# A change to a kernel

A Trainium2 kernel in raw Bass. Each change is traced through the code before it is run; then its result is given, and at the end why.

## The inputs

From the reference program:

~~~python
D_MODEL = 1024
BATCH = 1
SEQ = 512
DEPTH = 1
CHUNK = 64
N_LEFT_CHUNKS = 8
BAND = (N_LEFT_CHUNKS + 1) * CHUNK
D_MIX = D_MODEL
D_ATTN = D_MIX // 2
HEAD_DIM = 64
N_HEADS = D_ATTN // HEAD_DIM
D_POOL = D_MIX - D_ATTN
POOL_WINDOWS = (2, 4, 8, 16)
N_POOL_GROUPS = len(POOL_WINDOWS)
POOL_GROUP_DIM = D_POOL // N_POOL_GROUPS
REL_CLIP = 128
N_REL = 2 * REL_CLIP + 1
D_FF = 2816
D_IN = 3 * D_ATTN + D_POOL
EPS = 1e-6
NEG_INF = -1e30
N_DIFF_HEADS = 4
DIFF_HEAD_DIM = 64
DIFF_V_DIM = 2 * DIFF_HEAD_DIM
DIFF_WIDTH = N_DIFF_HEADS * DIFF_V_DIM
N_MLSTM_HEADS = 4
MLSTM_QK_DIM = 64
MLSTM_V_DIM = 128
MLSTM_WIDTH = N_MLSTM_HEADS * MLSTM_V_DIM
MIX_WIDTH = DIFF_WIDTH + MLSTM_WIDTH
CONV_WIDTH = 4
Q_BLOCK = 128
D_FF_2 = 4 * D_MODEL
ROPE_THETA = 10000.0
IN_WIDTH = sum(IN_SIZES)
IN_OFFSETS = tuple(int(o) for o in np.cumsum(IN_SIZES)[:-1])
CONV_CH = 2 * N_MLSTM_HEADS * MLSTM_QK_DIM
_drawn_inputs = setup_inputs
def setup_inputs(seed=0):
    out = dict(first_inputs(seed))
    for name, value in second_inputs(seed + 1).items():
        if name != "x":
            out[name + "_2"] = value
    return out
def setup_inputs(seed=0):
    import zlib
    import numpy as np
    out = dict(_drawn_inputs(seed))
    spreads = {}
    factors = {'q_norm': 4.405, 'k_norm': 4.821, 'conv_b_2': 8.0, 'b_igate_2': 8.0, 'lambda_k2_2': 6.17}
    for name, (base, spread) in spreads.items():
        noise = np.random.default_rng([zlib.crc32(name.encode()), seed]).standard_normal(out[name].shape)
        drawn = base * np.exp(spread * noise) if base else spread * noise
        out[name] = __import__('jax').numpy.asarray(drawn.astype(out[name].dtype))
    for name, factor in factors.items():
        out[name] = (out[name] * factor).astype(out[name].dtype)
    return out
~~~

## The kernel

This version passes the check below. Parts that the changes do not touch are left out, as marked.

~~~python
from contextlib import ExitStack
import numpy as np
import concourse.bass as bass
from concourse import mybir
ALU = mybir.AluOpType
ACT = mybir.ActivationFunctionType
F32 = mybir.dt.float32
F32R = mybir.dt.float32r
P = 128
S = 512
TT = S // P
D = 1024
# ... lines 13 to 30 left out
C_IDENT, C_FLIP, C_SWAP, C_HSUM, C_ONES, C_MASKT, C_CAUSAL = (128 * i for i in range(7))
C_HROW = 7 * 128
C_COS, C_SIN = C_HROW, C_HROW + 512
C_SEL4 = C_HROW + 1024
C_POOL = C_SEL4 + 512
C_ALL = C_POOL + 64
def shape_constants():
# ... lines 38 to 42 left out
    c[partner, C_SWAP + p] = 1.0
# ... lines 44 to 69 left out
BLK, NBLK = numbered([
# ... lines 71 to 73 left out
    ("gate", 1), ("dqk", 8), ("dv", 4), ("mqk", 4), ("mv", 4), ("mo", 4), ("out2", 8),
    ("f3_up0", HALF), ("f3_dn0", 2 * DT), ("f3_up1", HALF), ("f3_dn1", 2 * DT)])
RES, NRES = numbered([
# ... lines 77 to 79 left out
    ("gate", 1), ("dqk", 8), ("dv", 4), ("mqk", 4), ("mv", 4), ("mo", 4), ("out2", 8),
# ... lines 81 to 94 left out
def build(nc, t):
    with ExitStack() as ctx:
        def sb(name, shape, dt=F32, stack=ctx):
            return stack.enter_context(nc.sbuf_tensor(name, shape, dt))
        def sem(name):
            return ctx.enter_context(nc.semaphore(name))
# ... lines 101 to 104 left out
        over = []
        for r in range(3):
            with ExitStack() as s:
                over.append(sb(f"region{r}_f32", [P, 16, S], F32, s))
# ... lines 109 to 115 left out
        const = sb("const", [P, C_ALL])
# ... lines 117 to 148 left out
        rel_back = sb("rel_back", [HEADS, REL_ROW])
        with ExitStack() as s:
            ff_z = sb("ff_z", [P, 2, S], F32, s)
            ff_t = sb("ff_t", [P, 2, S], F32, s)
            with ExitStack() as s2:
                ff_u = sb("ff_u", [P, 2, S], F32, s2)
                ff_s = sb("ff_s", [P, 2, S], F32, s2)
                y_tmp = sb("y_tmp", [P, 2, S], F32, s2)
            with ExitStack() as s2:
                f3_rest = sb("f3_rest", [P, DT, S], F32R, s2)
        with ExitStack() as s:
            u_pad = sb("u_pad", [P, 4, PAD + S], F32, s)
            win = sb("win", [P, 2, PAD + S], F32, s)
            with ExitStack() as s2:
                head_sq = sb("head_sq", [P, 2, S], F32, s2)
                head_select = sb("head_select", [P, 2 * S], F32R, s2)
                head_rows = sb("head_rows", [P, S], F32R, s2)
            with ExitStack() as s2:
                a_s = sb("a_s", [P, 2, S], F32, s2)
                a_p = sb("a_p", [P, 3, S], F32, s2)
                bias = sb("bias", [P, 4, S], F32, s2)
                a_min = sb("a_min", [P, 4 * HEADS], F32, s2)
                a_sum = sb("a_sum", [P, 4 * HEADS], F32, s2)
                a_rec = sb("a_rec", [P, 4 * HEADS], F32, s2)
                a_full, a_bc = sq, sq_sum
        with ExitStack() as s:
            max_rows = sb("max_rows", [P, S], F32R, s)
            rstd_rows = sb("rstd_rows", [P, S], F32R, s)
            select4 = sb("select4", [P, TT * P], F32R, s)
            gate_col = sb("gate_col", [P, 2, TT, MH], F32, s)
            a_col, comb_col = gate_col[:, 0, :, :], gate_col[:, 1, :, :]
            floor_col = sb("floor_col", [P, TT, MH], F32, s)
            m_ss = sb("m_ss", [P, MH * TT], F32, s)
            m_dn = sb("m_dn", [P, MH * TT], F32, s)
            m_fac = sb("m_fac", [P, MH * TT], F32, s)
            with ExitStack() as s2:
# ... lines 185 to 191 stand in the diff
                d_mask = sq_sum[:, 0, :]
                d_min = sb("d_min", [P, 32], F32, s2)
                d_sum = sb("d_sum", [P, 32], F32, s2)
                d_rec = sb("d_rec", [P, 32], F32, s2)
                d_lam = sb("d_lam", [P, 16], F32, s2)
                c_acc = sb("c_acc", [P, 4, S], F32, s2)
            with ExitStack() as s2:
                m_e = sb("m_e", [P, 3, S], F32, s2)
                m_dm = sb("m_dm", [P, 2, TT, P], F32, s2)
                m_num = sb("m_num", [P, MH, 2, 2 * MV], F32, s2)
                m_tok = sb("m_tok", [P, 2, TT, P], F32, s2)
                m_sqs = sq[:].rearrange("p a (b n) -> p (a b) n", n=P)
                m_full = m_e
                d_full = m_tok[:].rearrange("p a b n -> p a (b n)")
        x_tok = over[2][:, 0:8, :].rearrange("p a b -> p (a b)").rearrange("p (t d) -> p t d", t=TT)
        qk_raw = over[2][:, 8:16, :]
        by_token = lambda a: a.rearrange("p a b -> p (a b)").rearrange("p (t d) -> p t d", t=TT)
        mixed = by_token(over[2][:, 0:8, :])
        x_turn = by_token(over[2][:, 8:16, :])
        x_rows = by_token(x[:, 0:8, :])
        post_row = const[:, C_COS:C_COS + D]
        square_row = sq[:].rearrange("p a b -> p (a b)")
        out_row = sq_sum[:].rearrange("p a b -> p (a b)")
        def x_bank(n):
            return bank[2 + n % 6]
        def f3_half(t, c):
            return over[1][:, (12 if c else 4) + t, :]
        def f3_out(t, c):
            return over[1][:, (8 if c else 0) + t, :]
        def f3_in(k):
            return (part[1][:, k, :], part[1][:, 8 + k, :]) if k < 4 else (f3_rest[:, k - 4, :], f3_rest[:, k, :])
        def out2_bank(c, t):
            return bank[(6, 7, 1, 0)[t] if c else t]
        def f3_bank(c, t):
            return bank[(RES["f3_dn0"] + t) % BANKS if c else 4 + t]
        o_diff = over[1][:, 4:8, :]
# ... lines 228 to 230 left out
        plain = over[2][:, 8:13, :].rearrange("p a b -> p (a b)").rearrange("p (b n) -> p b n", n=P)
# ... lines 232 to 239 left out
        mv_plain = over[2][:].rearrange("p a b -> p (a b)")[:, 0:TT * MH * MV].rearrange("p (k h c) -> p k h c", k=TT, h=MH)
        def weight_of(u):
            return over[2][:, 8 + u % WSLOTS, 0:S - u % TT * P]
        def num_bank(h, j):
            return (6, 7, 1)[(2 * h + j // 2) % 3]
        bank = [ctx.enter_context(nc.psum_tensor(f"bank{i}", [P, S], F32)) for i in range(8)]
# ... lines 246 to 253 left out
        acc_ready, acc_free = sem("acc_ready"), sem("acc_free")
# ... lines 255 to 269 left out
        w_dram = {n: t[n][0] for n in ("ffn1_w_gate", "ffn1_w_up", "ffn1_w_down", "w_in", "w_out",
                                       "ffn2_w_gate", "ffn2_w_up", "ffn2_w_down", "w_in_2", "w_out_2",
                                       "w_up_2", "w_down_2")}
        w_dram = {n: a.rearrange("(k p) n -> p k n", p=P) for n, a in w_dram.items()}
        CI = lambda c, n=P, rows=P: const[0:rows, c:c + n]
# ... lines 275 to 280 left out
        def free_bank(pe, r, it=None, step=0):
# ... lines 282 to 286 left out
        def block_ready(pe, b, it=None, step=0):
# ... lines 288 to 296 left out
        def w_tiles(b, width=P):
            hi, lo = w_high[b % RING], w_low[b % RING]
            return (hi[:].rearrange("p (k n) -> p k n", n=width), lo[:].rearrange("p (k n) -> p k n", n=width))
        def fetch(sp, b, src, it=None, step=0, width=P):
            if it is not None:
                sp.wait_ge(w_used, it * step + (b - RING + 1))
            elif b >= RING:
                sp.wait_ge(w_used, b - RING + 1)
            dst = w_raw[b % RING][:].rearrange("p (k n) -> p k n", n=width)
            nk = src.shape[1]
            sp.dma_start(dst[:, 0:nk, :], src).then_inc(landed[b % RING], 16)
        def sp_up(sp, name, mats, ht0, tiles):
            per = RING // len(mats)
            def turn(it):
                q = 0
                for j in range(per):
                    for m in mats:
# ... lines 314 to 317 left out
                        if it is None:
                            src = w_dram[m][:, :, (ht0 + j) * P:(ht0 + j + 1) * P]
                        else:
                            src = w_dram[m][:, :, bass.ds(it * (per * P) + (ht0 + j) * P, P)]
                        fetch(sp, b, src, it, RING)
                        q += 1
            first = 1 if BLK[name] == 0 else 0
            if first:
                turn(None)
                sp.dma_start(const[:, P:C_ALL], t["const"][:, P:C_ALL]).then_inc(const_in, 16)
            with sp.Fori(first, tiles // per) as it:
                turn(it)
        def sp_down(sp, name, m, k0, nk):
            pieces = [(min(k, k0 + nk - 8), 8) for k in range(k0, k0 + nk, 8)]
            per = RING // len(pieces)
            with sp.Fori(0, DT // per) as it:
                q = 0
                for j in range(per):
                    for k, n in pieces:
                        fetch(sp, BLK[name] + q, w_dram[m][:, k:k + n, bass.ds(it * (per * P) + j * P, P)], it, RING)
                        q += 1
        def sp_cols(sp, name, m, tiles, col0):
            for j in range(tiles):
                fetch(sp, BLK[name] + j, w_dram[m][:, :, col0 + j * P:col0 + (j + 1) * P])
        def sp_rows(sp, name, m, col0):
            for j in range(4):
                fetch(sp, BLK[name] + j, w_dram[m][:, 2 * j:2 * j + 2, col0:col0 + S], width=S)
        def sp_half(sp, name, m, c, k0, blocks):
            for j in range(blocks):
                fetch(sp, BLK[name] + blocks * c + j, w_dram[m][:, k0 + 2 * j:k0 + 2 * j + 2, c * S:(c + 1) * S], width=S)
        out_stored, x_spilled, y_final = sem("out_stored"), sem("x_spilled"), sem("out_part_ready")
        x_returned = [sem(f"x_returned{c}") for c in range(4)]
        x_spill = nc.dram_tensor("x_spill", [P, TT, D], F32).ap()
        rel_pad_dram = nc.dram_tensor("rel_padded_rows", [HEADS, REL_ROW], F32).ap()
        rel_rep_dram = nc.dram_tensor("rel_repeated_rows", [P, HEADS * REL_ROW], F32).ap()
        y_sq, h_stat, h_std, h_rec, h_bc, qk_full_ready = (sem(n) for n in (
            "head_sq_ready", "head_stat_added", "head_std_ready", "head_rstd_ready", "head_bc_ready",
            "qk_full_ready"))
        h_turned, h_rows_hi, h_rows_lo = sem("head_rstd_turned"), sem("head_rows_hi"), sem("head_rows_lo")
        e_rturned, e_rows_hi, e_rows_lo = sem("d_rstd_turned"), sem("d_rows_hi"), sem("d_rows_lo")
        select_made, select4_made = sem("head_select_made"), sem("select4_made")
        a_score, a_biased, a_exp, a_turned, a_thi, a_tlo, a_weighed, a_ohi, a_olo = (sem(n) for n in (
            "scores_ready", "scores_biased", "exp_ready", "probs_turned", "turned_hi",
            "turned_lo", "values_weighed", "head_out_hi", "head_out_lo"))
        a_recip, a_spread, a_spread_out, a_normed = sem("sums_inverted"), sem("inverses_spread"), sem("inverses_copied"), sem("head_out_normed")
        far_copied = sem("far_copied")
        pool_done, pd_hi, pd_lo = sem("pooled"), sem("pooled_hi"), sem("pooled_lo")
        x_scaled = sem("x_scaled")
        g_abs, g_exp, g_ln, g_rows, g_turn, g_cols = (sem(n) for n in (
            "gate_abs", "gate_exp", "gate_ln", "gate_rows_ready", "gate_turned", "gate_cols_ready"))
        rope_in_sem = sem("rope_tables_in")
        rows_filled = sem("rows_filled")
        tables_scaled = sem("rope_tables_scaled")
        r_perm, r_cos = sem("rope_swapped"), sem("rope_cos_ready")
        r_full = sem("rope_ready")
        e_score, e_biased, e_exp, e_prob, e_turned, e_kept, e_out, e_sq, e_copied, e_stat, e_var, e_std, e_rec, e_bc, e_full, e_hi, e_lo = (
            sem("d_" + n) for n in ("scores_ready", "scores_masked", "exp_ready", "probs_ready", "probs_turned",
                                    "turned_kept", "out_ready", "sq_ready", "out_copied", "stat_added",
                                    "variance_ready", "std_ready", "rstd_ready", "bc_ready", "normed", "normed_hi", "normed_lo"))
        c_sum, c_tanh, c_act, c_hi, c_lo, mo_tanh = (sem(n) for n in (
            "conv_ready", "conv_tanh", "conv_silu", "conv_hi", "conv_lo", "gate_o_tanh"))
        mv_ready = sem("mv_ready")
        m_bc, m_score, m_diag, m_exp, m_prod, m_pv, m_floor, m_nsq, m_ncp, m_var, m_std, m_scaled, m_turned, m_norm, m_hi, m_lo = (
            sem("m_" + n) for n in ("rows_spread", "scores_ready", "diag_ready", "exp_ready", "weights_ready", "values_added", "floor_ready", "num_sq_ready",
                                    "num_copied", "variance_ready", "std_ready", "num_scaled", "num_turned",
                                    "normed", "normed_hi", "normed_lo"))
        block = ctx.enter_context(nc.Block())
        @block.sync
        def _(sp):
            sp.dma_start(const[:, 0:P], t["const"][:, 0:P]).then_inc(ident_in, 16)
            for c in range(4):
                cols = slice(2 * P * c, 2 * P * (c + 1))
                sp.dma_start(x_tok[:, :, cols], t["x"][0].rearrange("(t p) d -> p t d", p=P)[:, :, cols]).then_inc(x_in[c], 16)
                if c == 0:
                    fetch(sp, 0, w_dram["ffn1_w_gate"][:, :, 0:P])
            fetch(sp, 1, w_dram["ffn1_w_up"][:, :, 0:P])
            sp_up(sp, "f1_up0", ("ffn1_w_gate", "ffn1_w_up"), 0, HALF)
            sp_down(sp, "f1_dn0", "ffn1_w_down", 0, HALF)
            sp_up(sp, "f1_up1", ("ffn1_w_gate", "ffn1_w_up"), HALF, FT - HALF)
            sp_down(sp, "f1_dn1", "ffn1_w_down", HALF, FT - HALF)
            sp_cols(sp, "qk", "w_in", 8, 0)
            sp_rows(sp, "v", "w_in", S * 2)
            for j in range(4):
                fetch(sp, BLK["u"] + j, w_dram["w_in"][:, :, 3 * S + (3 - j) * P:3 * S + (4 - j) * P])
            fetch(sp, BLK["poolw"], t["pool_w"][0].rearrange("g c d -> c g d"))
            sp_cols(sp, "out1", "w_out", 8, 0)
            sp.wait_ge(qk_full_ready, 8)
            sp.dma_start(const[:, C_COS:C_COS + 2 * S], t["const"][:, C_ALL:]).then_inc(rope_in_sem, 16)
            sp_up(sp, "f2_up0", ("ffn2_w_gate", "ffn2_w_up"), 0, HALF)
            sp_down(sp, "f2_dn0", "ffn2_w_down", 0, HALF)
            sp_up(sp, "f2_up1", ("ffn2_w_gate", "ffn2_w_up"), HALF, FT - HALF)
            sp_down(sp, "f2_dn1", "ffn2_w_down", HALF, FT - HALF)
            b = BLK["gate"]
            sp.wait_ge(w_used, b - RING + 1)
            gw = w_raw[b % RING][:].rearrange("p (k n) -> p k n", n=P)
# ... lines 413 to 420 stand in the diff
                src = t[name][0].copy()
                return bass.AP(src.tensor, src.offset, [[0, P], [1, D]])
            sp.wait_ge(r_full, 8)
            sp.dma_start(post_row, row("norm_mix_post_2")).then_inc(rows_in, 16)
            sp_cols(sp, "mo", "w_in_2", 4, 2560)
            sp_half(sp, "out2", "w_out_2", 0, 0, 4)
            sp.wait_ge(e_biased, 8 * DH)
            sp.dma_start(out_row, row("norm_mlp_post_2")).then_inc(rows_in, 16)
            sp_half(sp, "out2", "w_out_2", 1, 0, 4)
            sp_up(sp, "f3_up0", ("w_up_2",), 0, HALF)
            for c in range(2):
                sp_half(sp, "f3_dn0", "w_down_2", c, 0, 8)
            sp_up(sp, "f3_up1", ("w_up_2",), HALF, HALF)
            for c in range(2):
                sp_half(sp, "f3_dn1", "w_down_2", c, HALF, 8)
            for i in range(2 * TT):
                t_, c = i // 2, 1 - i % 2
                sp.wait_ge(y_final, i + 1)
                sp.dma_start(t["out"][0][t_ * P:(t_ + 1) * P, c * S:(c + 1) * S],
                             x_rows[:, t_, c * S:(c + 1) * S]).then_inc(out_stored, 16)
            sp.wait_ge(out_stored, 16 * 2 * TT)
        SMALL = []
        @block.scalar
        def _(act):
            def load(dst, src):
                SMALL.append(1)
                with nc.allow_non_contiguous_dma("small vectors, once"):
                    act.dma_start(dst, src).then_inc(small_in, 16)
            def column(v):
                return v.rearrange("(n p) -> p n", p=P)
            act.dma_start(rel_rows[:], t["rel_bias"][0]).then_inc(rel_in, 16)
            with nc.allow_non_contiguous_dma("small vectors, once"):
                act.dma_start(gains[:, 0, :], column(t[GAINS[0]][0])).then_inc(gain_in, 16)
            smalls = [(gains[:, i + 1, :], column(t[n][0])) for i, n in enumerate(GAINS[1:])]
            smalls += [(qk_gain[64 * half:64 * half + 64, i:i + 1], t[n].rearrange("a d -> d a"))
                       for i, n in enumerate(("q_norm", "k_norm")) for half in range(2)]
            smalls += [(pool_gain[:], column(t["pool_scale"][0]))]
# ... lines 458 to 570 left out
            def ffn(f, hid):
# ... lines 572 to 574 left out
                def each(n):
                    if f == 1 and n == 0:
                        act.wait_ge(small_in, 16 * len(SMALL))
                        act.wait_ge(const_in, 16)
                        act.copy(ones_r[:], CI(C_ONES)).then_inc(ev_hi, 1)
# ... lines 580 to 590 left out
            def bias_load(h):
                if h >= 4:
                    act.wait_ge(a_biased, 2 * TT * (h // 2 - 1))
                for row0, width in ((0, 192), (64, 256)):
                    at = REL_ROW * h + P - 1 - row0
                    first = rel_rep_dram[row0:row0 + 1, at:at + 1].copy()
                    skew = bass.AP(first.tensor, first.offset, [[HEADS * REL_ROW - 1, 64], [1, width]])
                    act.dma_start(bias[row0:row0 + 64, h % 4, 256:256 + width], skew).then_inc(bias_in[h % 4], 16)
# ... lines 599 to 604 left out
            for i in range(8):
# ... lines 606 to 608 left out
                if i == 3:
                    act.copy(head_select[:], const[:, C_HROW:C_HROW + 2 * S]).then_inc(select_made, 1)
# ... lines 611 to 700 left out
            split_hi(BLK["dqk"] + AHEAD)
            act.copy(select4[:], const[:, C_SEL4:C_SEL4 + TT * P]).then_inc(select4_made, 1)
# ... lines 703 to 712 left out
            def rope_in(i):
                act.wait_ge(acc_ready, RES["dqk"] + i + 1)
                if i >= 4:
                    act.wait_ge(r_full, i - 3)
                act.activation(rope_y[:, i % 4, :], bank[(RES["dqk"] + i) % BANKS][:], ACT.Copy,
                               scale=-0.125 if i < 4 else 1.0).then_inc(acc_free, 1)
            for i in range(8):
                if i > 0:
                    split_hi(BLK["dqk"] + i + AHEAD)
# ... lines 722 to 724 left out
            for i in range(6, 8):
# ... lines 726 to 728 left out
                split_hi(BLK["dv"] + i - 6 + AHEAD)
            for i in range(2, 4):
                split_hi(BLK["dv"] + i + AHEAD)
            for i in range(TT):
                act.wait_ge(acc_ready, RES["dv"] + i + 1)
                act.activation(over[2][:, i, :], bank[(RES["dv"] + i) % BANKS][:], ACT.Identity,
# ... lines 735 to 913 left out
        def _(dve):
            chained = [0]
            def link(ins):
                chained[0] += 1
                ins.then_inc(v1, 1)
                dve.wait_ge(v1, chained[0])
# ... lines 920 to 995 left out
            def add_half(n, acc):
                dve.scalar_tensor_tensor(x[:, n, :], acc[:], 0.5, x[:, n, :], ALU.mult, ALU.add).then_inc(acc_free, 1)
# ... lines 998 to 1013 left out
            def pad_rows():
# ... lines 1015 to 1022 left out
                for s_ in range(4):
                    link(dve.memset(bias[0:64, s_, 448:512], BIG))
                    ins = dve.memset(bias[:, s_, 0:256], 0.0)
                ins.then_inc(bias_cleared, 1)
            def small_products():
# ... lines 1028 to 1032 left out
                link(dve.tensor_scalar(qk_gain[:, 0:1], qk_gain[:, 0:1], -0.125, None, ALU.mult))
                link(dve.tensor_scalar(diff_gain[:], diff_gain[:], 1.0 - LAM_INIT, None, ALU.mult))
                link(dve.tensor_scalar(mlstm_gain[:], mlstm_gain[:], 0.5, None, ALU.mult))
            def lam_finish():
                dve.wait_ge(ev_hi, 3)
                link(dve.tensor_tensor(neg_lam[:], lam_ex[:, 1:2], lam_ex[:, 0:1], ALU.subtract))
                link(dve.tensor_scalar(neg_lam[:], neg_lam[:], -LAM_INIT, None, ALU.add))
            def ffn(f, hid):
# ... lines 1041 to 1050 left out
                def two(n, acc):
                    dve.scalar_tensor_tensor(y_tmp[:, n % 2, :], acc[:], 0.5, x[:, n, :], ALU.mult, ALU.add).then_inc(acc_free, 1)
# ... lines 1053 to 1068 left out
            dve.tensor_copy(head_rows[:], const[:, C_HROW:C_HROW + S]).then_inc(select_made, 1)
# ... lines 1070 to 1076 left out
            for i in range(8):
# ... lines 1078 to 1080 left out
                dve.scalar_tensor_tensor(over[1][:, i, :], qk_raw[:, i, :], qk_gain[:, i // 4:i // 4 + 1],
                                         bank[6 + i % 2][:], ALU.mult, ALU.mult).then_inc(qk_full_ready, 1)
            for i in range(TT):
                acc = result(RES["v"] + i)
                dve.tensor_scalar(over[2][:, i, :], acc[:], r_col[:, i:i + 1], None, ALU.mult).then_inc(acc_free, 1)
            def a_min_of(u):
# ... lines 1087 to 1093 left out
                dve.tensor_tensor_reduce(out=a_s[:, u % 2, 0:n], in0=bank[4 + u % 2][:, 0:n],
                                         in1=bias[:, h % 4, S - n:S], scale=1.0, scalar=3e38, op0=ALU.add,
# ... lines 1096 to 1162 left out
            for n in range(DT):
                acc = result(RES["out1"] + n)
                dve.tensor_tensor(x[:, n, :], acc[:], x[:, n, :], ALU.add).then_inc(acc_free, 1)
# ... lines 1166 to 1169 left out
            split_lo(BLK["dqk"] + AHEAD)
            for rows in (max_rows, rstd_rows):
                ins = dve.tensor_copy(rows[:], const[:, C_SEL4:C_SEL4 + S])
            ins.then_inc(rows_filled, 1)
            dve.wait_ge(std_ready, SPREAD["m2"] + 1)
            link(dve.reciprocal(r_col[:, 0:TT], std_col[:, 0:TT]))
            link(dve.tensor_tensor(r_col[:, 2 * TT:3 * TT], r_col[:, 0:TT], r_col[:, 0:TT], ALU.mult))
            dve.tensor_tensor(r_col[:, 3 * TT:4 * TT], bank[4][:, TT:2 * TT], r_col[:, 2 * TT:3 * TT], ALU.mult).then_inc(rcol_ready, 1)
            dve.wait_ge(std_ready, SPREAD["m2"] + 2)
            link(dve.reciprocal(r_col[:, 2 * TT:3 * TT], std_col[:, TT:2 * TT]))
            dve.tensor_tensor(r_col[:, TT:2 * TT], r_col[:, 0:TT], r_col[:, 2 * TT:3 * TT], ALU.mult).then_inc(recip_ready, 1)
            dve.wait_ge(rstd_ready, SPREAD["m2"] + 1)
            acc = result(RES["gate"])
            i_raw, f_raw = scan[:, 3, :], scan[:, 1, :]
            dve.tensor_tensor(i_raw, acc[0:MH, :], rstd[0:MH, :], ALU.mult)
            dve.tensor_tensor(f_raw, acc[32:32 + MH, :], rstd[32:32 + MH, :], ALU.mult).then_inc(acc_free, 1)
            dve.wait_ge(acc_free, RES["gate"] + 1)
            link(dve.tensor_scalar(scan[:, 0, :], f_raw, gate_b[0:MH, 1:2], 0.0, ALU.add, ALU.min))
            logf, f_sum, a_row, m_row = scan[:, 0, :], scan[:, 1, :], scan[:, 2, :], scan[:, 0, :]
            def gate_rows(part_):
                if part_ == 0:
                    dve.wait_ge(g_ln, 1)
                    dve.wait_ge(rows_filled, 1)
                    link(dve.tensor_tensor(logf, logf, scan[:, 2, :], ALU.subtract))
                    link(dve.tensor_tensor_scan(f_sum, logf, const[0:MH, C_SEL4:C_SEL4 + S], 0.0, ALU.add, ALU.min))
                if part_ == 1:
                    link(dve.scalar_tensor_tensor(a_row, i_raw, gate_b[0:MH, 0:1], f_sum, ALU.add, ALU.subtract))
                    link(dve.tensor_tensor_scan(m_row, a_row, a_row, 0.0, ALU.max, ALU.max))
                if part_ == 2:
                    link(dve.tensor_scalar(max_rows[0:MH, :], m_row, -1.0, None, ALU.mult))
                    link(dve.scalar_tensor_tensor(max_rows[32:32 + MH, :], m_row, -1.0, max_rows[0:MH, :].bitcast(F32), ALU.mult, ALU.subtract))
                if part_ == 3:
                    dve.tensor_tensor(f_sum, f_sum, m_row, ALU.add).then_inc(g_rows, 1)
            dve.wait_ge(rope_in_sem, 16)
            tables = const[:, C_COS:C_COS + 2 * S].rearrange("p (a n) -> p a n", a=2)
            dve.tensor_tensor(tables, tables, rstd[:].rearrange("p (a n) -> p a n", a=1).broadcast_to([P, 2, S]),
# ... lines 1206 to 1215 stand in the diff
                if i >= 2:
                    rope_sum(i - 2)
                if i >= 2:
                    gate_rows(i - 2)
            for i in range(6, 8):
                rope_sum(i)
                split_lo(BLK["dv"] + i - 6 + AHEAD)
            split_lo(BLK["dv"] + 2 + AHEAD)
            dve.wait_ge(g_turn, 1)
            dve.tensor_copy(gate_col[:].rearrange("p r t h -> p (r t h)"), bank[5][:, 0:2 * TT * MH]).then_inc(g_cols, 1)
            split_lo(BLK["dv"] + 3 + AHEAD)
            link(dve.memset(d_mask[:, 0:S - P], 0.0))
            link(dve.tensor_copy(d_mask[:, S - P:], CI(C_CAUSAL)))
            def d_min_of(u):
                n = (u // 2 % TT + 1) * P
                dve.wait_ge(e_score, u + 1)
                if u >= 2:
                    dve.wait_ge(e_exp, u - 1)
                dve.tensor_tensor_reduce(out=d_s[:, u % 2, 0:n], in0=bank[4 + u % 2][:, 0:n],
                                         in1=d_mask[:, S - n:S], scale=1.0, scalar=3e38, op0=ALU.add,
                                         op1=ALU.min, accum_out=d_min[:, u:u + 1]).then_inc(e_biased, 1)
            def d_combine(w):
                n = (w % TT + 1) * P
                p0, p1 = d_p[:, 2 * w % 6, 0:n], d_p[:, 2 * w % 6 + 1, 0:n]
                dve.wait_ge(e_exp, 2 * w + 2)
                link(dve.reciprocal(d_rec[:, w:w + 1], d_sum[:, 2 * w + 1:2 * w + 2]))
                link(dve.scalar_tensor_tensor(d_lam[:, w % 16:w % 16 + 1], d_sum[:, 2 * w:2 * w + 1], neg_lam[:], d_rec[:, w:w + 1],
                                              ALU.mult, ALU.mult))
                dve.scalar_tensor_tensor(p0, p1, d_lam[:, w % 16:w % 16 + 1], p0, ALU.mult, ALU.add).then_inc(e_prob, 1)
            def convolve(i):
                o, y = c_acc[:, i, :], mqk_raw[:, i, :]
                link(dve.tensor_scalar(o, y, conv_w[:, CONV - 1, i:i + 1], conv_b[:, i:i + 1], ALU.mult, ALU.add))
                for back in range(1, CONV):
                    ins = dve.scalar_tensor_tensor(o[:, back:], y[:, 0:S - back], conv_w[:, CONV - 1 - back, i:i + 1], o[:, back:], ALU.mult, ALU.add)
                    if back < CONV - 1:
                        link(ins)
                ins.then_inc(c_sum, 1)
            def m_diag_of(h):
# ... lines 1254 to 1256 left out
                dve.tensor_tensor(m_dm[:, h % 2, :, :], bank[0][:].rearrange("p (k n) -> p k n", n=P),
                                  const[:, C_MASKT:C_MASKT + P].rearrange("p (a n) -> p a n", a=1).broadcast_to([P, TT, P]),
                                  ALU.add).then_inc(m_diag, 1)
# ... lines 1260 to 1269 left out
            def conv_silu(i):
                dve.wait_ge(c_tanh, i + 1)
                dve.scalar_tensor_tensor(c_acc[:, i, :], mqk_raw[:, i, :], 1.0, c_acc[:, i, :], ALU.add, ALU.mult).then_inc(c_act, 1)
# ... lines 1273 to 1315 left out
            for u in range(MH * TT + 4):
# ... lines 1317 to 1324 left out
                if u == 1:
# ... lines 1326 to 1328 left out
                    link(dve.scalar_tensor_tensor(by_token(head_rstd), first, EPS, first, ALU.mult, ALU.mult))
                    dve.scalar_tensor_tensor(head_std[:, 0:TT * DH], bank[2][:, 0:TT * DH], 1.0 / P, head_rstd[:, 0:TT * DH],
                                             ALU.mult, ALU.add).then_inc(e_var, 1)
# ... lines 1332 to 1350 left out
            link(dve.scalar_tensor_tensor(per_head(m_dn[:]), per_head(den), -1.0, floor, ALU.mult, ALU.max))
            link(dve.tensor_tensor(m_dn[:], m_dn[:], den, ALU.max))
            link(dve.tensor_tensor(m_dn[:], m_dn[:], m_dn[:], ALU.mult))
            dve.wait_ge(m_nsq, MH * TT)
            dve.scalar_tensor_tensor(m_dn[:], m_dn[:], EPS, m_ss[:], ALU.mult, ALU.add).then_inc(m_var, 1)
            dve.wait_ge(m_std, 1)
            link(dve.reciprocal(m_fac[:], m_dn[:]))
# ... lines 1358 to 1363 left out
            def m_gated(h):
# ... lines 1365 to 1368 left out
                dve.scalar_tensor_tensor(m_full[:, h % 2, :], gate_o[:, h, :], 1.0, bank[4 + h % 2][:],
                                         ALU.add, ALU.mult).then_inc(m_norm, 1)
# ... lines 1371 to 1389 left out
            def mix_scale(t_):
                mix_gained(1, t_)
                dve.wait_ge(token_std, TOKEN_STD["mix"] + t_ + 1)
                link(dve.reciprocal(mix_r[:, t_:t_ + 1], mix_std[:, t_:t_ + 1]))
                if t_ >= 2:
                    dve.wait_ge(p_turned, t_ - 1)
                dve.tensor_scalar(mix_ident[:, t_ % 2, :], CI(C_IDENT), mix_r[:, t_:t_ + 1], None, ALU.mult).then_inc(p_ident, 1)
# ... lines 1397 to 1405 left out
            dve.tensor_scalar(mix_ss[:, 0, :], mix_ss[:, 0, :], EPS, None, ALU.add).then_inc(q_ready, 1)
# ... lines 1407 to 1417 left out
            def x_add(t_):
                dve.wait_ge(p_turned, t_ + 1)
                dve.scalar_tensor_tensor(x_rows[:, t_, :], mixed[:, t_, :], mix_r[:, t_:t_ + 1], x_rows[:, t_, :],
                                         ALU.mult, ALU.add).then_inc(x_new, 1)
# ... lines 1422 to 1436 left out
            link(dve.tensor_scalar(pre_ss[:], pre_ss[:], EPS, None, ALU.add))
            link(dve.reciprocal(pre_q[:, 0, :], pre_ss[:]))
            dve.tensor_tensor(pre_q[:, 1, :], pre_q[:, 0, :], pre_q[:, 0, :], ALU.mult).then_inc(q_ready, 1)
            up("f3_up1", part[0], False)
            def out_sum(c, t_):
                acc = f3_acc("f3_dn1", c, t_)
                dve.tensor_tensor(f3_half(t_, c), acc[:], f3_half(t_, c), ALU.add).then_inc(o_sum, 1)
# ... lines 1444 to 1447 left out
            def out_final(c, t_):
                dve.scalar_tensor_tensor(x_rows[:, t_, c * S:(c + 1) * S], f3_out(t_, c), out_r[:, t_:t_ + 1],
                                         x_rows[:, t_, c * S:(c + 1) * S], ALU.mult, ALU.add).then_inc(y_final, 1)
# ... lines 1451 to 1459 left out
            link(dve.tensor_tensor(out_ss[:, 0, :], out_ss[:, 0, :], pre_q[:, 1, :], ALU.mult))
            dve.tensor_scalar(out_ss[:, 0, :], out_ss[:, 0, :], EPS, None, ALU.add).then_inc(q_ready, 1)
            for t_ in range(TT):
# ... lines 1463 to 1465 left out
                link(dve.reciprocal(out_r[:, t_:t_ + 1], out_std[:, t_:t_ + 1]))
# ... lines 1467 to 1470 left out
        def _(pool):
            stepped = [0]
            def link(ins):
                stepped[0] += 1
                ins.then_inc(pool_step, 1)
                pool.wait_ge(pool_step, stepped[0])
            def add_square(i, which, first):
# ... lines 1478 to 1480 left out
                else:
                    pool.wait_ge(sq_added, i)
                    pool.tensor_tensor(sq_sum[:, which, :], sq_sum[:, which, :], sq[:, i % 2, :], ALU.add).then_inc(sq_added, 1)
# ... lines 1484 to 1489 left out
            for j in range(4):
# ... lines 1491 to 1494 left out
                for k in range(g + 1):
                    dst = win[:, k % 2, :]
                    link(pool.tensor_tensor(dst[:, PAD:], src[:, PAD:], src[:, PAD - 2 ** k:PAD - 2 ** k + S], ALU.add))
                    src = dst
                link(pool.tensor_tensor(src[:, PAD:2 * PAD], src[:, PAD:2 * PAD], const[:, C_POOL + 16 * g:C_POOL + 16 * (g + 1)], ALU.mult))
                link(pool.tensor_scalar(src[:, PAD:], src[:, PAD:], 0.5 ** (g + 1), None, ALU.mult))
# ... lines 1501 to 1508 left out
            for i in range(8):
                pool.wait_ge(acc_free, RES["dqk"] + i + 1)
                if i >= 2:
                    pool.wait_ge(r_full, i - 1)
                pool.tensor_tensor(rope_c[:, i % 2, :], rope_y[:, i % 4, :], const[:, C_COS:C_COS + S], ALU.mult).then_inc(r_cos, 1)
        @block.tensor
        def _(pe):
# ... lines 1516 to 1519 left out
            def norm_stat(name, sums=1):
                pe.wait_ge(sq_added, SQ[name] + DT * sums)
                for s_ in range(sums):
                    for i in range(TT):
                        mm = pe.matmul(bank[4][:, s_ * TT + i:s_ * TT + i + 1], sq_sum[:, s_, i * P:(i + 1) * P],
                                       const[:, C_ONES:C_ONES + 1], start=True, stop=True)
                mm.then_inc(stat_ready, 1)
            def norm_spread(name):
# ... lines 1528 to 1534 left out
                for i in range(TT):
                    mm = pe.matmul(bank[5][:, i * P:(i + 1) * P], r_col[:, col + i:col + i + 1].broadcast_to([P, P]), CI(C_IDENT),
# ... lines 1537 to 1627 left out
            for n in range(DT):
# ... lines 1629 to 1632 left out
                for i in range(TT):
                    mm = pe.transpose(x_bank(n)[:, i * P:(i + 1) * P], x_tok[:, i, n * P:(n + 1) * P], CI(C_IDENT))
                mm.then_inc(x_turned, 1)
            def lam_sum():
                pe.wait_ge(lam_made, 1)
                pe.matmul(bank[5][:, 0:2], const[0:64, C_ONES:C_ONES + P], lam_pr[0:64, :], start=True, stop=True).then_inc(lam_summed, 1)
# ... lines 1639 to 1647 left out
            def head_stat(i):
                pe.wait_ge(y_sq, i + 1)
                for t_ in range(TT):
                    c = 2 * HEADS * t_ + 2 * i
                    mm = pe.matmul(bank[4][:, c:c + 2], head_sq[:, i % 2, t_ * P:(t_ + 1) * P], const[:, C_HSUM:C_HSUM + 2],
                                   start=True, stop=True)
                mm.then_inc(h_stat, 1)
            def turn_rstd(dst, n, ready, done):
                pe.wait_ge(ready, 1)
                for t_ in range(TT):
                    mm = pe.transpose(dst[0:n, t_ * P:(t_ + 1) * P], head_rstd[:, n * t_:n * (t_ + 1)], CI(C_IDENT))
# ... lines 1659 to 1695 left out
            def a_scores(w):
                p, q = divmod(w, TT)
                n = (q + 1) * P
                for c in range(2):
# ... lines 1700 to 1704 left out
                    pe.matmul(bank[4 + c][:, 0:n], over[1][rows_, p, q * P:(q + 1) * P], over[1][rows_, 4 + p, 0:n],
                              start=True, stop=True).then_inc(a_score, 1)
            def a_weigh(p, k):
# ... lines 1708 to 1712 left out
                for c in range(2):
                    pe.matmul(bank[p % 2][64 * c:64 * (c + 1), k * P:], over[2][:, k, P * p + 64 * c:P * p + 64 * (c + 1)],
                              plain_keys(c, k), start=k == 0, stop=k == TT - 1).then_inc(a_weighed, 1)
            def a_weigh_cols(p, q0, q1):
# ... lines 1717 to 1720 left out
                for k in range(q1):
                    for c in range(2):
                        mm = pe.matmul(bank[p % 2][64 * c:64 * (c + 1), max(k, q0) * P:q1 * P],
                                       over[2][:, k, P * p + 64 * c:P * p + 64 * (c + 1)], plain_keys(c, k, max(k, q0), q1),
# ... lines 1725 to 1739 left out
            def a_turn(w):
                q = w % TT
                for c in range(2):
# ... lines 1743 to 1746 left out
                    for k in range(q + 1):
                        place = k if c == 0 else q - k
                        mm = pe.transpose(bank[6 + c][:, place * P:(place + 1) * P], a_p[:, u % 3, k * P:(k + 1) * P], CI(C_IDENT))
                    mm.then_inc(a_turned, 1)
            def a_spread_sums(p):
# ... lines 1752 to 1754 left out
                for q in range(TT):
                    for c in range(2):
                        at = 8 * p + TT * c + q
                        mm = pe.matmul(bank[2][64 * c:64 * (c + 1), q * P:(q + 1) * P], a_rec[:, at:at + 1].broadcast_to([P, 64]),
                                       CI(C_IDENT), start=True, stop=True)
                mm.then_inc(a_spread, 1)
            def d_turn(w):
# ... lines 1762 to 1765 left out
                for k in range(q + 1):
                    place = k if h % 2 == 0 else q - k
                    mm = pe.transpose(bank[6 + w % 2][:, place * P:(place + 1) * P], d_p[:, 2 * w % 6, k * P:(k + 1) * P], CI(C_IDENT))
                mm.then_inc(e_turned, 1)
            def d_weigh(h, k):
# ... lines 1771 to 1774 left out
                mm = pe.matmul(bank[h % 2][:, k * P:], over[2][:, k, P * h:P * (h + 1)], plain_keys(h % 2, k), start=k == 0, stop=k == TT - 1)
                if k == TT - 1:
                    mm.then_inc(e_out, 1)
            pe.wait_ge(h_rows_lo, 1)
            side_steps("u", 0, DT, x_in1, 5)
            pe.wait_ge(acc_free, RES["v"] + TT)
            pe.wait_ge(qk_full_ready, 8)
            fill = (2, 2, 2, 2, 2, 2, 2, 1, 1, 2, 2, 1, 1, 2, 0, 0)
            for w in range(2 * HEADS):
                p, q = divmod(w, TT)
                a_scores(w)
                if w >= 5:
                    a_weigh((w - 5) // TT, (w - 5) % TT)
                if w >= 1:
                    a_turn(w - 1)
                side_steps("u", DT + sum(fill[:w]), DT + sum(fill[:w + 1]), x_in1)
                if w >= 5 and q == 1:
                    a_spread_sums(p - 1)
            a_weigh(2, TT - 1)
            pool_product(0)
            a_weigh_cols(3, 0, TT - 1)
            a_turn(2 * HEADS - 1)
            a_spread_sums(3)
            pool_product(1)
            pool_product(2)
            a_weigh_cols(3, TT - 1, TT)
            pool_product(3)
            def mixed_in(k):
                if k == 7:
                    pe.wait_ge(a_normed, 3)
                if k >= 4:
                    pe.wait_ge(acc_free, RES["poolw"] + 8 - k)
                else:
                    pe.wait_ge(a_olo, 4)
            columns("out1", 8, lambda k: parts(1, k if k < 4 else 11 - k), need=mixed_in, order=(7, 6, 5, 4, 0, 1, 2, 3))
            ffn(2, 0, 1)
            x_in2 = lambda k: parts(0, k)
            block_ready(pe, BLK["gate"])
# ... lines 1813 to 1823 stand in the diff
                    pe.wait_ge(x_new, X_NEW["f2"] + DT)
                    pe.wait_ge(rstd_ready, SPREAD["m2"] + 1)
                if g >= 2:
                    pe.wait_ge(x_kept, g - 1)
                for j in range(4):
# ... lines 1829 to 1842 stand in the diff
                    pe.wait_ge(g_rows, 1)
                    pe.wait_ge(x_kept, 2 * TT)
                    for row, place in ((2, 0), (1, TT)):
                        for i in range(TT):
                            mm = pe.transpose(bank[5][:, (place + i) * MH:(place + i + 1) * MH], scan[:, row, i * P:(i + 1) * P],
                                              const[0:MH, C_IDENT:C_IDENT + MH])
                    mm.then_inc(g_turn, 1)
            values("dv", 0, after_dv)
            def d_scores(u):
                w, c = divmod(u, 2)
                h, q = divmod(w, TT)
                n, rows_ = (q + 1) * P, slice(64 * c, 64 * c + 64)
                if u >= 2:
                    pe.wait_ge(e_biased, u - 1)
                pe.matmul(bank[4 + u % 2][:, 0:n], over[1][rows_, h, q * P:(q + 1) * P], over[1][rows_, 4 + h, 0:n],
                          start=True, stop=True).then_inc(e_score, 1)
            def head_sums(dst, h, squares):
                for t_ in range(TT):
                    mm = pe.matmul(dst[:, MH * t_ + h:MH * t_ + h + 1], squares[:, t_ * P:(t_ + 1) * P], const[:, C_ONES:C_ONES + 1],
                                   start=True, stop=True)
                return mm
            def spread4(dst, h, rows):
                return pe.matmul(dst[:], select4[:, P * h:P * (h + 1)], rows[:], start=True, stop=True)
            def d_stat(h):
                pe.wait_ge(e_sq, h + 1)
                head_sums(bank[2], h, sq[:, h % 2, :]).then_inc(e_stat, 1)
            def m_spread_max(h):
                if h == 0:
                    pe.wait_ge(e_copied, 3)
                else:
                    pe.wait_ge(m_exp, TT * h)
                spread4(bank[0], h, max_rows).then_inc(m_bc, 1)
            def m_scores(u):
                h, k = divmod(u, TT)
                rows_ = slice(64 * (h % 2), 64 * (h % 2) + 64)
                qt, kt = h // 2, 2 + h // 2
# ... lines 1879 to 1922 left out
            pe.wait_ge(r_full, 8)
            pe.wait_ge(g_cols, 1)
            for w in range(4 * DH + 8):
                if w < 4 * DH:
                    d_scores(2 * w)
                    d_scores(2 * w + 1)
                    if w == 0:
                        pe.wait_ge(acc_free, RES["dv"] + TT)
# ... lines 1931 to 1968 left out
            def m_turn(h):
# ... lines 1970 to 1974 left out
                for t_ in range(TT):
                    mm = pe.transpose(bank[4 + h % 2][:, t_ * P:(t_ + 1) * P], m_tok[:, h % 2, t_, :], CI(C_IDENT))
# ... lines 1977 to 1991 left out
            def turn_mixed(t_):
# ... lines 1993 to 1998 left out
                for n in range(DT):
                    pe.matmul(where(n), x_rows[:, t_, n * P:(n + 1) * P], CI(C_IDENT), start=n % 4 == 0, stop=False)
# ... lines 2001 to 2092 left out
_INS = ["x", "ffn1_norm", "ffn1_w_gate", "ffn1_w_up", "ffn1_w_down", "mix_norm", "w_in", "q_norm", "k_norm", "rel_bias",
        "pool_w", "pool_scale", "w_out", "ffn2_norm", "ffn2_w_gate", "ffn2_w_up", "ffn2_w_down", "final_norm",
        "norm_mix_pre_2", "w_in_2", "conv_w_2", "conv_b_2", "b_igate_2", "b_fgate_2", "lambda_q1_2", "lambda_k1_2",
        "lambda_q2_2", "lambda_k2_2", "diff_norm_2", "mlstm_norm_2", "w_out_2", "norm_mix_post_2", "norm_mlp_pre_2",
        "w_up_2", "w_down_2", "norm_mlp_post_2"]
def kernel(**inputs):
# ... lines 2099 to 2102 left out
    for name in _INS + ["const"]:
        a = shape_constants() if name == "const" else np.ascontiguousarray(inputs[name])
# ... lines 2105 to 2110 left out
~~~

## The check

Each version is built for the chip and then run in the instruction-level simulator with its race detector on. The run must end, and the outputs must be finite and agree with the reference within bounds. A version can fail by a data race, a semaphore race, a deadlock, NaN or inf, wrong values, a read of memory that it has not written, or a refusal by the build. The simulator fills memory that was never written with NaN and refuses most reads of bytes that still belong to an earlier tile.

## Change 1, to the kernel above

~~~diff
--- before.py
+++ after.py
@@ -185,7 +185,7 @@
                 scan = sb("scan", [MH, 4, S], F32, s2)
                 rope_y = sb("rope_y", [P, 4, S], F32, s2)
                 rope_c = sb("rope_c", [P, 2, S], F32, s2)
-                rope_s = sb("rope_s", [P, 2, S], F32, s2)
+                rope_w = sb("rope_w", [P, 2, S], F32, s2)
             with ExitStack() as s2:
                 d_s = sb("d_s", [P, 2, S], F32, s2)
                 d_p = sb("d_p", [P, 6, S], F32, s2)
@@ -413,8 +413,20 @@
             with nc.allow_non_contiguous_dma("eight columns of w_in_2"):
                 sp.dma_start(gw[:, :, 0:MH], w_dram["w_in_2"][:, :, 3072:3076]).then_inc(landed[b % RING], 16)
                 sp.dma_start(gw[:, :, 32:32 + MH], w_dram["w_in_2"][:, :, 3076:3080]).then_inc(gate_in, 16)
-            sp_cols(sp, "dqk", "w_in_2", 8, 0)
-            sp_rows(sp, "dv", "w_in_2", 1024)
+            def swap_halves(i):
+                sp.wait_ge(acc_free, RES["dqk"] + i + 1)
+                if i >= 2:
+                    sp.wait_ge(r_full, i - 1)
+                for p0 in range(0, P, 32):
+                    p1 = p0 ^ 32
+                    sp.dma_start(rope_w[p0:p0 + 32, i % 2, :], rope_y[p1:p1 + 32, i % 4, :]).then_inc(r_perm, 16)
+            for j in range(8):
+                fetch(sp, BLK["dqk"] + j, w_dram["w_in_2"][:, :, j * P:(j + 1) * P])
+                if j >= 4:
+                    swap_halves(j - 4)
+            for j in range(4):
+                fetch(sp, BLK["dv"] + j, w_dram["w_in_2"][:, 2 * j:2 * j + 2, 1024:1024 + S], width=S)
+                swap_halves(4 + j)
             sp_cols(sp, "mqk", "w_in_2", 4, 1536)
             sp_rows(sp, "mv", "w_in_2", 2048)
             def row(name):
@@ -1206,10 +1218,10 @@
                               ALU.mult).then_inc(tables_scaled, 1)
             dve.wait_ge(tables_scaled, 1)
             def rope_sum(i):
-                dve.wait_ge(r_perm, i + 1)
-                link(dve.tensor_tensor(rope_s[:, i % 2, :], bank[6 + i % 2][:], const[:, C_SIN:C_SIN + S], ALU.mult))
+                dve.wait_ge(r_perm, 64 * (i + 1))
+                link(dve.tensor_tensor(rope_w[:, i % 2, :], rope_w[:, i % 2, :], const[:, C_SIN:C_SIN + S], ALU.mult))
                 dve.wait_ge(r_cos, i + 1)
-                dve.tensor_tensor(over[1][:, i, :], rope_c[:, i % 2, :], rope_s[:, i % 2, :], ALU.add).then_inc(r_full, 1)
+                dve.tensor_tensor(over[1][:, i, :], rope_c[:, i % 2, :], rope_w[:, i % 2, :], ALU.add).then_inc(r_full, 1)
             for i in range(8):
                 if i > 0:
                     split_lo(BLK["dqk"] + i + AHEAD)
@@ -1813,11 +1825,6 @@
             free_bank(pe, RES["gate"])
             finish(tile(BLK["gate"], RES["gate"], x_in2, need=lambda k: pe.wait_ge(xt_lo, GEN["m2"] + k + 1), m=36))
             norm_stat("m2", 2)
-            def swap_halves(i):
-                pe.wait_ge(acc_free, RES["dqk"] + i + 1)
-                if i >= 2:
-                    pe.wait_ge(r_full, i - 1)
-                pe.matmul(bank[6 + i % 2][:], CI(C_SWAP), rope_y[:, i % 4, :], start=True, stop=True).then_inc(r_perm, 1)
             def turn_x(g):
                 t_, half = divmod(g, 2)
                 if g == 0:
@@ -1829,14 +1836,10 @@
                     mm = pe.transpose(bank[4 + half][:, j * P:(j + 1) * P], x[:, 4 * half + j, t_ * P:(t_ + 1) * P], CI(C_IDENT))
                 mm.then_inc(x_turned, 1)
             def after_dqk(i):
-                if i >= 3:
-                    swap_halves(i - 3)
                 if i >= 2:
                     turn_x(i - 2)
             columns("dqk", 8, x_in2, after_dqk, need=lambda k: norm_spread("m2") if k == 6 else None)
             def after_dv(j):
-                for i in ((5, ), (6,), (7,), (), (), (), (), ())[j]:
-                    swap_halves(i)
                 if j < 2:
                     turn_x(6 + j)
                 if j == 2:
~~~

### Trace

1. The diff in order.
 - Hunk 1 renames `rope_s` to `rope_w`, with the same [P, 2, S] F32 shape and the same place in its stack.
 - Hunk 2 unrolls `sp_cols` for "dqk" and `sp_rows` for "dv" on the sync queue. It mixes in `swap_halves(0..7)`, each four SBUF-to-SBUF DMAs from `rope_y` slot i % 4 into `rope_w` slot i % 2. Each DMA adds 16 to `r_perm`.
 - Hunk 3 changes the Vector wait to 64 * (i + 1), multiplies `rope_w` in place by the sine table and adds from `rope_w`.
 - Hunk 4 removes the matmul form of `swap_halves`, which wrote banks 6 and 7.
 - Hunk 5 removes its calls from `after_dqk` and `after_dv`.

2. Space and names. The rename keeps the byte count, and no printed line still names `rope_s`. `rope_y` and `rope_w` are both F32, so no cast is asked of a sync-issued DMA, and both ends are SBUF. Each piece is 32 partitions of a contiguous 2 KiB row, starting at 0, 32, 64 or 96, so the descriptor count is tiny. Nothing there refuses the build.

3. Permutation. For p0 = 0, 32, 64, 96, `p1 = p0 ^ 32` gives 32, 0, 96, 64. That exchanges the halves of each 64-wide head. The old product used `C_SWAP`, filled by `c[partner, C_SWAP + p] = 1.0`. The definition of `partner` is left out, but `DIFF_HEAD_DIM` of 64 has half width 32, which agrees. The entries are all +1.0, so the sign lives in the sine table and a plain copy can stand in. All 128 partitions of `rope_w` are written before use if the wait is sound.

4. Fetches. The unrolled loops give dqk columns j * P and dv rows 2j with column 1024, width S. These match `sp_cols(..., 8, 0)` and `sp_rows(..., 1024)`. Block numbers and landed slots are unchanged.

5. Does the source hold its data when a swap starts? `swap_halves(0)` waits for `acc_free` at RES["dqk"] + 1, and the increment that brings it is attached to the `act.activation` writing `rope_y` slot 0. For i = 4 the value is RES["dqk"] + 5, which follows `rope_in(4)`. The reads of `rope_y` are ordered after their writer by those waits.

6. Is the destination slot free? `swap_halves(2)` writes `rope_w` slot 0 and waits for `r_full` at 1. `rope_sum(0)` sends that increment on its last instruction, the add that reads slot 0, and the multiply before it is linked. For i = 7 the wait is `r_full` at 6, reached by `rope_sum(5)`, which read slot 1. Reuse of the slots closes on that line.

7. The completion count, first trips. After fetch dqk+4, the sync queue issues the four DMAs of set 0, bringing up to 64. It then issues fetch dqk+5, which waits only for `w_used`, and then set 1, which waits only for `acc_free` at RES["dqk"] + 2. The guard `if i >= 2` leaves set 1 without any wait on `r_full`, and no line on the sync queue waits on `r_perm`. Can set 1 be in flight while set 0 is unfinished? `acc_free` comes from `rope_in(1)` and `w_used` from the matmul pipeline. Neither follows the landing of set 0, so nothing prevents it.

8. What does `dve.wait_ge(r_perm, 64)` then prove? Suppose 48 of the increments of set 0 have landed, and 16 early ones of the DMAs of set 1. The count is 64, the Vector engine goes on, and some partitions of `rope_w` slot 0 may be unwritten. The Trainium skill's DMA page says completion is not FIFO per issuing engine. It also describes this very arithmetic: two DMAs in flight on one semaphore let a later one's early completions fill the earlier one's count. Issue on one queue does not order them.

9. Middle trip. `swap_halves(4)` waits for `r_full` at 3, so sets 0 to 2 have been consumed, but set 3 may still be in flight. The wait for set 3 is 256, and increments of set 4 can supply part of it. The `r_full` guard always lags two sets, so each adjacent pair overlaps. On the last trip, set 7 needs 512, which is the sum of everything; only that wait is unambiguous.

10. Consequence on memory. The multiply in `rope_sum(0)` writes `rope_w` slot 0 in place, while a late DMA of set 0 may still write it. `rope_in(4)` overwrites `rope_y` slot 0 after `r_full` at 1, which no longer proves that set 0's reads ended. Both data hazards follow from the same ambiguous wait.

11. Could the sync queue deadlock? Fetch dqk+n for n >= 5 stands behind `swap_halves(n - 5)`, so it needs `rope_in(n - 5)`. The scalar engine splits block dqk + i + AHEAD in trip i, and which `rope_in` has run by then lies in lines 722 to 724. The value of AHEAD is also left out. A cycle would appear if the split needs a fetch held behind a `rope_in` later on the same queue; the printed lines neither show nor exclude it.

12. Removed PE work. Banks 6 and 7 lose a writer and a reader together. Attention still begins behind `pe.wait_ge(r_full, 8)`. `turn_x` keeps its own `x_kept` waits on banks 4 and 5. The pool engine's `rope_c` path waits on `acc_free` and `r_full` as before. No wait went missing with the removed calls.

13. Weighing. The `r_perm` fault exists from the very first wait, on increments that nothing orders, and it is a fault of the counting itself. The data hazards are its results, and the possible deadlock rests on unseen lines. The forecast is that the race detector reports a semaphore race at the wait on `r_perm` in `rope_sum`.

Verdict before the run: it fails with a semaphore race (chance of passing: 9 in 100).

### Result

The version failed with a semaphore race.

~~~text
SemaphoreRace: DVE (I-3552) waits for semaphore $208 rope_swapped >= 64, which can be met by SP (I-430) (incremented it to 16), SP (I-431) (incremented it to 32), SP (I-432) (incremented it to 48), SP (I-433) (incremented it to 64) and also by SP (I-433) (incremented it to 64), SP (I-437) (incremented it to 80), SP (I-438) (incremented it to 96), SP (I-439) (incremented it to 112): on hardware the wait may pass after either.
~~~

## Trying a fix

Steps 7 to 9 found this: set 0 (I-430 to I-433) and set 1 (I-437 to I-439 named) both raise `rope_swapped`, so I-3552's 64 is ambiguous. Each set must start only after the previous set's full count; a sync-queue wait supplies that for every adjacent pair.

~~~diff
--- before.py
+++ after.py
@@ -416,4 +416,6 @@
             def swap_halves(i):
                 sp.wait_ge(acc_free, RES["dqk"] + i + 1)
+                if i >= 1:
+                    sp.wait_ge(r_perm, 64 * i)
                 if i >= 2:
                     sp.wait_ge(r_full, i - 1)
~~~

Before set i starts, `r_perm` has reached 64 * i, the sum of all earlier increments. Set i then supplies exactly the 64 that `rope_sum(i)` awaits, and later increments follow those counted. The wait depends only on DMAs already issued, so it adds no cycle and takes no semaphore. The step 11 deadlock remains a risk, but the message shows set 1 was issued past fetch dqk+5, so a pass is likely. Chance of passing: 85 in 100.

The patched version passed the check.

The run confirms that the added wait removes the race and closes no cycle; the patched version was not run on a chip. It cures the fault but orders more than needed. "Each set must start only after the previous set's full count" is too strong: alternating semaphores with matching counts would also do. The overlap of adjacent sets is given up, and fetches behind a swap wait as well.

## Why change 1 failed

The rule is in the Trainium skill's DMA page: completion is not FIFO per issuing engine, and two DMAs in flight on one semaphore can fill each other's count. Before the change, each set was one matmul with one increment, and by the skill's TensorE page matmuls complete in program order.

A chip would likely be harmed: by the DMA page the early wait can pass while some partitions of `rope_w` are stale. Not run on a chip.

The trace in hindsight. The verdict before the run was right. Steps 7 and 8 decided it: set 1 has no `r_full` guard, and increments of both sets together can meet the wait: 48 + 16 in step 8, and in the message 16 from I-433 with 48 from I-437 to I-439. Step 6 holds for the readers of a slot only: while the count is ambiguous, `r_full` does not prove that every DMA of the earlier set has landed. Step 11 left a deadlock open as a doubt resting on left-out lines. The patched version keeps the same queue order, adds a wait to it and passes, so there is no deadlock; fetch dqk+5 does stand behind `swap_halves(0)`. Step 3 leaned on the left-out definition of `partner`, and the agreeing outputs support it. The late-DMA hazards of step 10 disappear in the patched version, because each wait there proves that its whole set landed.

To carry over. When a compute step that signalled one semaphore is replaced by DMAs, check whether the next group of DMAs can be issued before the previous group has landed. If it can, give the groups in flight together separate semaphores, or start each group only after the full count of the one before, or after the consumer's wait for that count.
